# A change to a kernel

A Trainium2 kernel in raw Bass. Each change is traced through the code before it is run; then its result is given, and at the end why.

## The inputs

From the reference program:

~~~python
D_MODEL = 1024
BATCH = 1
SEQ = 512
DEPTH = 1
RWKV_HEADS = 8
RWKV_HEAD_DIM = 64
RWKV_DIM = RWKV_HEADS * RWKV_HEAD_DIM
RWKV_W_LORA = 64
RWKV_A_LORA = 64
RWKV_G_LORA = 128
RWKV_GN_EPS = 64e-5
MLA_HEADS = 8
MLA_Q_LORA = 256
MLA_KV_LORA = 128
MLA_NOPE_DIM = 64
MLA_ROPE_DIM = 32
MLA_V_DIM = 64
MLA_DIM = MLA_HEADS * MLA_V_DIM
ROPE_BASE = 10000.0
DIFF_HEADS = 4
DIFF_QK_DIM = 64
DIFF_V_DIM = 2 * DIFF_QK_DIM
DIFF_DIM = DIFF_HEADS * DIFF_V_DIM
REL_BUCKETS = 32
REL_MAX_DISTANCE = 128
D_FF = 2816
CONV_WIDTH = 3
N_BRANCHES = 3
Q_BLOCK = 128
NORM_EPS = 1e-6
RWKV_COLS = 3 * RWKV_DIM + RWKV_W_LORA + RWKV_A_LORA + RWKV_G_LORA
MLA_COLS = MLA_Q_LORA + MLA_KV_LORA + MLA_ROPE_DIM
DIFF_COLS = 2 * (DIFF_HEADS * 2 * DIFF_QK_DIM) + DIFF_DIM
GATE_COLS = N_BRANCHES * D_MODEL
IN_COLS = RWKV_COLS + MLA_COLS + DIFF_COLS + GATE_COLS
IN_SPLITS = (RWKV_COLS, RWKV_COLS + MLA_COLS, RWKV_COLS + MLA_COLS + DIFF_COLS)
DEPTH_2 = 2
HEAD_DIM = 64
NSA_HEADS = 8
def setup_inputs(seed=0):
    out = dict(first_inputs(seed))
    for name, value in second_inputs(seed + 1).items():
        if name != "x":
            out[name + "_2"] = value
    return out
def setup_inputs(seed=0):
    import zlib
    import numpy as np
    out = dict(_drawn_inputs(seed))
    spreads = {}
    factors = {'b_gate': 2.701,
     'rwkv_w2': 42.75,
     'rwkv_a0': 5.14,
     'rwkv_k_k': 21.028,
     'rwkv_k_a': 3.632,
     'rwkv_ln_w': 15.892,
     'rwkv_ln_b': 42.897,
     'mla_q_norm': 8.0,
     'mla_kv_norm': 8.0,
     'diff_subln': 12.096,
     'ffn_conv_b': 12.802,
     'cmp_pe_2': 8.0,
     'gm_ln_g_2': 4.086,
     'gm_ln_b_2': 4.77,
     'gm_bs_2': 3.224,
     'norm_ffn': 5.568}
    for name, (base, spread) in spreads.items():
        noise = np.random.default_rng([zlib.crc32(name.encode()), seed]).standard_normal(out[name].shape)
        drawn = base * np.exp(spread * noise) if base else spread * noise
        out[name] = jnp.asarray(drawn.astype(out[name].dtype))
    for name, factor in factors.items():
        out[name] = (out[name] * factor).astype(out[name].dtype)
    return out
~~~

## The kernel

This version passes the check below. Parts that the changes do not touch are left out, as marked.

~~~python
import math
from contextlib import ExitStack
from itertools import chain
import numpy as np
import concourse.bass as bass
from concourse import mybir
F32 = mybir.dt.float32
F32R = mybir.dt.float32r
BF16 = mybir.dt.bfloat16
I32 = mybir.dt.int32
ALU = mybir.AluOpType
ACT = mybir.ActivationFunctionType
AX = mybir.AxisListType.X
MUL, ADD, SUB, MAX = ALU.mult, ALU.add, ALU.subtract, ALU.max
T = 512
D = 1024
DFF = 2816
NEG = -1e30
NST = 5
NWS = 3
HID = 11
def c128(start):
    return np.arange(start, start + 128)
# ... lines 24 to 50 left out
    def tables(pos):
        ang = pos.astype(np.float32)[None, :] * inv[p % 32][:, None]
        return np.cos(ang.astype(np.float64)), sgn * np.sin(ang.astype(np.float64))
# ... lines 54 to 60 left out
def offsets(sizes):
    at, off = 0, {}
    for k, n in sizes:
        off[k] = (at, n)
        at += n
    return off, at
VECS = [("norm_mix", "norm_mix", (0,), 8), ("b_gate", "b_gate", (0,), 24), ("mu", "rwkv_mu", (0,), 14),
# ... lines 68 to 77 left out
    def activation(self, *a, **kw):
        return lambda eng: eng.activation(*a, **kw)
    def tensor_tensor(self, *a, **kw):
        return lambda eng: eng.tensor_tensor(*a, **kw)
    def tensor_scalar(self, *a, **kw):
        return lambda eng: eng.tensor_scalar(*a, **kw)
    def scalar_tensor_tensor(self, *a, **kw):
        return lambda eng: eng.scalar_tensor_tensor(*a, **kw)
    def tensor_reduce(self, *a, **kw):
        return lambda eng: eng.tensor_reduce(*a, **kw)
    def reciprocal(self, *a, **kw):
        return lambda eng: eng.reciprocal(*a, **kw)
    def memset(self, *a, **kw):
        return lambda eng: eng.memset(*a, **kw)
    def tensor_copy(self, *a, **kw):
        return lambda eng: eng.tensor_copy(*a, **kw)
    def tensor_tensor_scan(self, *a, **kw):
        return lambda eng: eng.tensor_tensor_scan(*a, **kw)
    def matmul(self, *a, **kw):
        return lambda eng: eng.matmul(*a, **kw)
    def transpose(self, *a, **kw):
        return lambda eng: eng.transpose(*a, **kw)
QUEUED = Queued()
class Prog:
    ENG = ("pe", "act", "dve", "pool", "sp")
    def __init__(self, nc, ctx):
        self.nc = nc
        self.q = {e: [] for e in self.ENG}
        self.sem = {e: ctx.enter_context(nc.semaphore("s_" + e)) for e in self.ENG}
        self.n = {e: 0 for e in self.ENG}
        self.seen = {e: {} for e in self.ENG}
        self.ctx = ctx
        self.bank_free = [[] for _ in range(8)]
        self.banks = list(range(8))
        self.loads = []
    def semaphore(self, name):
        return self.ctx.enter_context(self.nc.semaphore(name))
    def wait(self, e, toks):
        for tok in toks:
            if tok is None:
                continue
            if isinstance(tok, list):
                self.wait(e, tok)
                continue
            sem, v = tok
            if self.seen[e].get(id(sem), 0) < v:
                self.seen[e][id(sem)] = v
                self.q[e].append(lambda eng, sem=sem, v=v: eng.wait_ge(sem, v))
    def emit(self, e, toks, fn, inc=True):
        self.wait(e, toks)
        fn = fn(QUEUED)
        if inc:
            self.n[e] += 1
            sem = self.sem[e]
            self.q[e].append(lambda eng: fn(eng).then_inc(sem, 1))
            return (sem, self.n[e])
        self.q[e].append(fn)
    def now(self, e):
        return (self.sem[e], self.n[e])
    def act(self, fn, *toks, alone=False):
        return self.emit("act", [None if alone else self.now("act"), *toks], fn)
    def dve(self, fn, *toks, alone=False):
        return self.emit("dve", [None if alone else self.now("dve"), *toks], fn)
    def pool(self, fn, *toks, alone=False):
        return self.emit("pool", [None if alone else self.now("pool"), *toks], fn)
    def pe(self, fn, *toks, inc=False):
        return self.emit("pe", toks, fn, inc)
    def load(self, out, src, *toks, e="sp"):
        sem = self.semaphore(f"d{len(self.loads)}")
        self.wait(e, toks)
        self.q[e].append(lambda eng: eng.dma_start(out, src).then_inc(sem, 16))
        self.loads.append((sem, 16))
        return (sem, 16)
    def barrier(self):
        toks = [self.now(x) for x in ("pe", "act", "dve", "pool")]
        for e in ("pe", "act", "dve", "pool"):
            self.wait(e, toks)
        return toks
    def bank(self):
        b = self.banks.pop(0)
        return Bank(self, b)
class Bank:
    def __init__(self, k, b):
        self.k, self.b, self.ap = k, b, k.psum[b]
        self.first = True
    def mm(self, out, lhsT, rhs, start, stop, *toks, inc=False):
        toks = list(toks)
        if self.first:
            toks.append(self.k.bank_free[self.b])
            self.first = False
        return self.k.pe(lambda e: e.matmul(out, lhsT, rhs, start=start, stop=stop, skip_group_check=True), *toks, inc=inc)
    def tr(self, out, in_, ident, *toks, inc=False):
        toks = list(toks)
        if self.first:
            toks.append(self.k.bank_free[self.b])
            self.first = False
        return self.k.pe(lambda e: e.transpose(out, in_, ident), *toks, inc=inc)
    def free(self, *toks):
        self.k.bank_free[self.b] = list(toks)
        self.k.banks.append(self.b)
class Weights:
    def __init__(self, k, plan, stage, wh, wl):
# ... lines 180 to 186 left out
        self.dsem = [k.semaphore(f"w{i}") for i in range(NST)]
        self.stage_free = [[] for _ in range(NST)]
        self.split_free = [[] for _ in range(NWS)]
        self.ready = {}
        self.at = None
    def _is_raw(self, n):
        return self.plan[n] if self.plan is not None else self.raw[n]
# ... lines 194 to 221 left out
    def _load(self, n, sem, dst):
        self.k.q["sp"].append(lambda eng: eng.dma_start(dst, self.k.wdram[n]).then_inc(sem, 16))
    def block(self, spec, raw=False):
# ... lines 225 to 233 left out
        cols = slice(j * 128, j * 128 + 128)
        if raw:
            return self.stage[n % NST][:, cols], tok
        return self.wh[w][:, cols], self.wl[w][:, cols], tok
    def wide(self, spec, n512=True):
        assert len(self.specs) % 4 == 0
        name, idx, rows, cols = spec
        for j in range(4):
            h, l, tok = self.block((name, idx, rows, cols[j * 128:(j + 1) * 128]))
            if j == 0:
                h0, l0 = h, l
        w = self.ready[self.cur][0]
        o = (len(self.specs) % 8 or 8) * 128 - 512
        return self.wh[w][:, o:o + 512], self.wl[w][:, o:o + 512], tok
    def slab(self, name, idx, row, col):
        assert self.last()
        for j in range(8):
            _, tok = self.block((name, idx, c128(row), c128(col + 128 * j)), raw=True)
        return self.stage[self.cur % NST], tok
    def used(self, tok):
        n = self.cur
        if self.raw[n]:
            self.stage_free[n % NST] = [tok]
        else:
            self.split_free[self.ready[n][0]] = [tok]
    def last(self):
        return len(self.specs) % 8 == 0
    def pad(self):
        while len(self.specs) % 8:
            self.specs.append(None)
class Arena:
    def __init__(self, base, at, cols):
        self.base, self.at, self.end = base, at, cols
    def t(self, cols):
        a = self.at
        self.at += cols
        assert self.at <= self.end, (self.at, self.end)
        return self.base[:, a:a + cols]
    def ts(self, n, cols):
        return [self.t(cols) for _ in range(n)]
def fe(spec_cols, name, idx, kt, mt_rows=None):
    return [(name, idx, c128(k * 128) if mt_rows is None else mt_rows[k * 128:(k + 1) * 128], spec_cols) for k in range(kt)]
def finish(steps):
    while True:
        try:
            next(steps)
        except StopIteration as e:
            return e.value
def alternate(*gens):
    gens = list(gens)
    while gens:
        for g in list(gens):
            if next(g, gens) is gens:
                gens.remove(g)
            else:
                yield
class Net:
    def __init__(self, k, W, mem):
        self.k, self.W, self.m = k, W, mem
        self.kc, self.vec = mem["kc"], mem["vec"]
        self.X = [mem["X"][:, t * T:(t + 1) * T] for t in range(8)]
        self.HH = [mem["HH"][:, t * T:(t + 1) * T] for t in range(8)]
        self.HL = [mem["HL"][:, t * T:(t + 1) * T] for t in range(8)]
        self.AH = [mem["AH"][:, t * T:(t + 1) * T] for t in range(12)]
        self.YR = [mem["YR"][:, t * T:(t + 1) * T] for t in range(8)]
        self.AL = [mem["AL"][:, t * T:(t + 1) * T] for t in range(12)]
    def C(self, name, a=0, b=None):
        at, n = self.m["koff"][name]
        return self.kc[:, at + a:at + (n if b is None else b)]
    def V(self, name, i):
        at, n = self.m["voff"][name]
        assert i < n
        return self.vec[:, at + i:at + i + 1]
    def linear(self, *a):
        return finish(self.linear_steps(*a))
    def linear_steps(self, specs, hi, lo, ready):
# ... lines 310 to 322 left out
    def finish_slab(self):
        if not self.W.last():
            self.W.used(self.k.now("pe"))
            self.W.pad()
    def split(self, src, hi, lo, *toks):
        k = self.k
        a = k.act(lambda e: e.activation(hi, src, ACT.Copy), *toks, alone=True)
        return k.dve(lambda e: e.tensor_tensor(lo, src, hi.bitcast(F32), SUB), a, *toks, alone=True)
    def sums_start(self, tmp=None):
        self.ss = dict(b=self.k.bank(), tmp=tmp or self.m["nrm"][0:2], held=None, n=0, pe=[None, None])
    def _sums_mm(self, stop):
        s, k = self.ss, self.k
        sq, tok, i = s["held"]
        s["pe"][i % 2] = s["b"].mm(s["b"].ap, self.C("ones"), sq, i == 0, stop, tok, inc=True)
    def sums_add(self, x, tok):
        s, k = self.ss, self.k
        i = s["n"]
        s["n"] += 1
        sq = s["tmp"][i % 2]
        if s["held"] is not None:
            self._sums_mm(False)
        a = k.act(lambda e: e.activation(sq, x, ACT.Square), tok, s["pe"][i % 2])
        s["held"] = (sq, a, i)
    def sums_end(self, dim, eps, out, *toks):
        k, b = self.k, self.ss["b"]
        self._sums_mm(True)
        v = k.dve(lambda e: e.tensor_scalar(out, b.ap, 1.0 / dim, float(eps), MUL, ADD), k.now("pe"), *toks)
        b.free(v)
        a = k.act(lambda e: e.activation(out, out, ACT.Sqrt), v)
        return k.dve(lambda e: e.reciprocal(out, out), a)
    def rstd(self, tiles, dim, eps, tmp, out, *toks):
        self.sums_start(tmp)
        for x in tiles:
            self.sums_add(x, list(toks))
        return self.sums_end(dim, eps, out)
    def norm_split(self, src, gain, rs, tmp, hi, lo, tok, shift=None):
        k = self.k
        pe = k.now("pe")
        n, used, out, held = len(tmp), {}, [], None
        def rest(s, i, a):
            if shift is None:
                v = k.dve(lambda e: e.tensor_tensor(lo[i], s, hi[i].bitcast(F32), SUB), a)
            else:
                v = k.dve(lambda e: e.scalar_tensor_tensor(lo[i], s, shift(i), hi[i].bitcast(F32), ADD, SUB), a)
            out.append(v)
        for i, x in enumerate(src):
            s = tmp[i % n]
            v = k.dve(lambda e: e.scalar_tensor_tensor(s, x, gain(i), rs, MUL, MUL), tok, pe)
            if held:
                rest(*held)
            if shift is None:
                a = k.act(lambda e: e.activation(hi[i], s, ACT.Copy), v, alone=True)
            else:
                a = k.act(lambda e: e.activation(hi[i], s, ACT.Identity, bias=shift(i)), v, alone=True)
            held = (s, i, a)
        rest(*held)
        return out
    def softmax_exp(self, s, P, st, tok, p_free):
        k = self.k
        v = k.dve(lambda e: e.tensor_reduce(st[:, 0:1], s, AX, MAX, negate=True), tok, p_free, alone=True)
        return k.act(lambda e: e.activation(P, s, ACT.Exp, bias=st[:, 0:1], accum_out=st[:, 1:2]), v, alone=True)
    def softmax_factor(self, st, tok, gate=None):
        k = self.k
        v = k.dve(lambda e: e.reciprocal(st[:, 2:3], st[:, 1:2]), tok, alone=True)
        if gate is None:
            return st[:, 2:3]
        k.dve(lambda e: e.tensor_scalar(st[:, 3:4], st[:, 2:3], gate, None, MUL))
        return st[:, 3:4]
    def pipeline(self, items, stages, offsets):
        n = len(items)
        for step in range(n + offsets[-1]):
            for s in range(len(stages)):
                if 0 <= step - offsets[s] < n:
                    stages[s](items[step - offsets[s]])
            yield
    def causal_mm(self, b, i, q, kk, tok):
        n = (i + 1) * 128
        b.mm(b.ap[:, 0:n], q[:, i * 128:n], kk[:, 0:n], True, False, tok)
        return b.mm(b.ap[:, n - 128:n], self.m["identb"], self.m["causalb"], False, True, inc=True)
    def turn(self, P, nk, PT, tok, pt_free, rows=128):
        k = self.k
        b = k.bank()
        for kt in range(nk):
            last = b.tr(b.ap[0:rows, kt * 128:(kt + 1) * 128], P[:, kt * 128:kt * 128 + rows], self.C("ident"), tok, inc=kt == nk - 1)
        a = k.act(lambda e: e.activation(PT[0:rows, 0:nk * 128], b.ap[0:rows, 0:nk * 128], ACT.Copy), last, pt_free, alone=True)
        b.free(a)
        return a, last
    def ffn(self, up, down, act_tile, resid, ready, fill=iter(()), every=1):
        k, W = self.k, self.W
        for half in range(2):
            done_before = k.now("pe")
            ready2 = []
            for j in range(HID):
                g = half * HID + j
                bg, tg = self.linear(fe(c128(g * 128), *up, 8), self.HH, self.HL, ready)
                if g % every == 0:
                    next(fill, None)
                bv, tv = self.linear(fe(c128(DFF + g * 128), *up, 8), self.HH, self.HL, ready)
                f, tok = act_tile(g, bg, tg, bv, tv)
                ready2.append(self.split(f, self.AH[j], self.AL[j], tok, done_before))
# ... lines 423 to 426 left out
            for m in range(8):
                specs = [(down[0], down[1], c128((half * HID + j) * 128), c128(m * 128)) for j in range(HID)]
                b, t = self.linear(specs, self.AH, self.AL, ready2)
                r = resid(m, b, t)
                b.free(r)
# ... lines 432 to 434 left out
def rwkv(net, A, oR, ready):
    k, W, C, V = net.k, net.W, net.C, net.V
    EH = math.exp(-0.5)
    w2a2, g2, wa, gs = A.ts(4, 512)
    tw = k.load(w2a2, k.dram["w2a2"], e="pool")
    tg = k.load(g2, k.dram["g2"], e="pool")
    raw = A.ts(2, 513)
    for r in raw:
        k.dve(lambda e, r=r: e.memset(r[:, 0:1], 0.0))
    for n in ("w0", "a0", "k_a"):
        at, nc = net.m["voff"][n]
        h = net.vec[:, at:at + nc]
        k.dve(lambda e, h=h: e.tensor_scalar(h, h, 0.5, None, MUL))
    names = ["ld", "L", "c", "ci", "cp", "a", "kk", "kn", "sq", "bb", "At", "Bt", "Kt", "Rt", "bon", "G", "Bk", "Kk"]
    HT, NC = 256, 4
    def v3(a):
        return a.rearrange("p (c t) -> p c t", c=NC)
    def bc(m):
        return m.unsqueeze(1).to_broadcast([128, NC, 64])
    def stream(raw):
        last = {}
        def own(*es):
            return [last.get(e) for e in es]
        def act(fn, *toks):
            last["act"] = k.act(fn, own("act"), *toks, alone=True)
            return last["act"]
        def dve(fn, *toks):
            last["dve"] = k.dve(fn, own("dve"), *toks, alone=True)
            return last["dve"]
        def proj(col_tile, out, *toks):
            b, t = net.linear(fe(c128(col_tile * 128), "w_in", (0,), 8), net.HH, net.HL, ready)
            a = act(lambda e: e.activation(raw[:, 1:513], b.ap, ACT.Copy), t, own("dve"), k.boot)
            b.free(a)
            dve(lambda e: e.tensor_tensor(out, raw[:, 0:512], raw[:, 1:513], SUB), a, *toks)
            return dve(lambda e: e.scalar_tensor_tensor(out, out, V("mu", col_tile), raw[:, 1:513], MUL, ADD))
        def mm(b, out, lhsT, rhs, *toks):
            last["pe"] = b.mm(out, lhsT, rhs, True, True, *toks, inc=True)
            return last["pe"]
        def pairs(b, lhsT, rhs, *toks, rhs_fixed=None):
            for c in range(NC):
                cc = slice(64 * c, 64 * c + 64)
                for p in range(2):
                    rows = slice(64 * p, 64 * p + 64)
                    r = rhs_fixed[rows, :] if rhs_fixed is not None else rhs[rows, cc]
                    last["pe"] = b.mm(b.ap[rows, cc], lhsT[rows, cc], r, True, True, *toks, inc=(p == 1 and c == NC - 1)) or last.get("pe")
            return last["pe"]
        def copy_out(b, dst, tok):
            a = act(lambda e: e.activation(dst, b.ap[:, 0:HT], ACT.Copy), tok, own("pe", "dve"))
            b.free(a)
            return a
        def masked(b, dst, mask, tok):
            v = dve(lambda e: e.tensor_tensor(v3(dst), v3(b.ap[:, 0:HT]), bc(C(mask)), MUL), tok, own("pe", "act"))
            b.free(v)
            return v
        def run(hps, rkv, tiles, S, U):
            rt5, kt5, vt5 = rkv
            for hp in hps:
                for i, dst in enumerate(rkv):
                    proj(4 * i + hp, dst, own("pe", "act"))
                    yield
                tS = dve(lambda e: e.memset(S, 0.0), own("pe"))
                for half in range(2):
                    yield from part(hp, slice(HT * half, HT * half + HT), rkv, tiles, S, U, tS)
                    tS = last["dve"]
        def part(hp, hs, rkv, tiles, S, U, tS):
# ... lines 500 to 523 left out
            t = dve(lambda e: e.tensor_scalar(s["kk"], kt_, V("k_k", hp), None, MUL))
            a = act(lambda e: e.activation(s["sq"], s["kk"], ACT.Square), t)
            b = k.bank()
            t = mm(b, b.ap[:, 0:HT], C("bones"), s["sq"], a)
            yield
            a = act(lambda e: e.activation(s["sq"], b.ap[:, 0:HT], ACT.Sqrt), t)
            b.free(a)
            dve(lambda e: e.tensor_scalar(s["sq"], s["sq"], 1e-12, None, MAX), a)
            dve(lambda e: e.reciprocal(s["sq"], s["sq"]))
            dve(lambda e: e.tensor_tensor(s["kk"], s["kk"], s["sq"], MUL))
            yield
            dve(lambda e: e.tensor_scalar(s["kn"], s["a"], 1.0, V("k_a", hp), SUB, MUL), ta)
# ... lines 536 to 543 left out
            t = dve(lambda e: e.tensor_tensor(s["Rt"], s["c"], rt, MUL))
            tb = dve(lambda e: e.scalar_tensor_tensor(s["sq"], rt, V("r_k", hp), s["kn"], MUL, MUL))
            b = k.bank()
            t1 = pairs(b, s["Bt"], s["At"], t)
# ... lines 548 to 570 left out
            b = k.bank()
            t1 = mm(b, b.ap[:, 0:HT], C("bones"), s["sq"], tb)
            v = dve(lambda e: e.tensor_tensor(s["bon"], b.ap[:, 0:HT], vt, MUL), t1)
            b.free(v)
# ... lines 575 to 594 left out
            def off_diagonal(m, *toks):
                return dve(lambda e: e.tensor_tensor(v3(s["NTm"]), v3(s["NT"]), bc(C(f"u{m}")), MUL), *toks)
            t = off_diagonal(2, own("pe"))
            for m in (2, 4, 8, 16, 32):
# ... lines 599 to 606 left out
                if m < 32:
                    b2 = k.bank()
                    t2 = pairs(b2, s["XT"], s["Gm"])
                    v = dve(lambda e, b2=b2: e.tensor_tensor(s["X"], s["X"], b2.ap[:, 0:HT], SUB), t2)
                    b2.free(v)
                tx = dve(lambda e, b1=b1: e.tensor_tensor(s["XT"], s["XT"], b1.ap[:, 0:HT], SUB), t1, own("pe"))
# ... lines 613 to 658 left out
            yield
            a = act(lambda e: e.activation(s["sq"], s["y"], ACT.Square), v)
            b = k.bank()
            t1 = mm(b, b.ap[:, 0:HT], C("bones"), s["sq"], a)
            v = dve(lambda e: e.tensor_scalar(s["sq"], b.ap[:, 0:HT], 1.0 / 64, 64e-5, MUL, ADD), t1)
            b.free(v)
            yield
            a = act(lambda e: e.activation(s["sq"], s["sq"], ACT.Sqrt), v)
            dve(lambda e: e.reciprocal(s["sq"], s["sq"]), a)
            dve(lambda e: e.tensor_tensor(s["y"], s["y"], s["sq"], MUL))
            yield
            dve(lambda e: e.tensor_scalar(s["y"], s["y"], V("ln_w", hp), V("ln_b", hp), MUL, ADD))
            dve(lambda e: e.tensor_tensor(s["y"], s["y"], s["bon"], ADD))
            dve(lambda e: e.tensor_tensor(oR[hp][:, hs], s["y"], s["G"], MUL))
            yield
        return act, proj, run
    act, proj, run = stream(raw[0])
    t = proj(12, wa, k.now("dve"))
    twa = act(lambda e: e.activation(wa[0:64, :], wa[0:64, :], ACT.Tanh), t)
    t = proj(13, gs)
    tgs = act(lambda e: e.activation(gs, gs, ACT.Sigmoid), t)
    k.wait("act", [k.now("dve")])
    runs = [r((2 * i, 2 * i + 1), A.ts(3, 512), A.ts(18, HT), A.t(64), A.t(64))
            for i, r in enumerate((run, stream(raw[1])[2]))]
    for n in range(10 ** 6):
        for r in list(runs):
            if (r is runs[0] or n >= SKEW) and next(r, runs) is runs:
                runs.remove(r)
        if not runs:
            break
        yield
    net.finish_slab()
def rope(net, tab_c, tab_s, perm, src_bank, tok, x, out, tmp, n=512, scale=1.0, free=None):
    k = net.k
    a = k.act(lambda e: e.activation(x, src_bank.ap[:, 0:n], ACT.Copy, scale=scale), tok, free or [k.now("dve"), k.now("pe")], alone=True)
    src_bank.free(a)
    b = k.bank()
    t = b.mm(b.ap[:, 0:n], perm, x, True, True, a, inc=True)
    v = k.dve(lambda e: e.tensor_tensor(tmp, b.ap[:, 0:n], tab_s, MUL), t, free)
    b.free(v)
    v = k.dve(lambda e: e.tensor_tensor(x, x, tab_c, MUL), a, t)
    if out is None:
        return v
    return k.dve(lambda e: e.tensor_tensor(out, x, tmp, ADD))
def mla(net, A, oM, ready):
    k, W, C, V = net.k, net.W, net.C, net.V
    m = net.m
    base = 1792
    cq, ckv = A.ts(2, 512), A.t(512)
    for i, dst in enumerate(cq + [ckv]):
        b, t = net.linear(fe(c128(base + i * 128), "w_in", (0,), 8), net.HH, net.HL, ready)
        a = k.act(lambda e, b=b, dst=dst: e.activation(dst, b.ap, ACT.Copy), t)
        b.free(a)
    cosT, sinT = A.ts(2, 512)
    ang, tmp, t2, kr, tr = m["nrm"][1:6]
    posi = tmp.bitcast(I32)
    tp = k.load(posi, k.dram["pos"].partition_broadcast(128), e="pool")
    k.dve(lambda e: e.tensor_copy(ang, posi), tp)
    k.dve(lambda e: e.tensor_scalar(ang, ang, C("invf"), None, MUL))
    PI2 = [6.28125, 0.0019350051879882812, 3.0198e-07]
    PI2[2] = 2 * math.pi - PI2[0] - PI2[1]
    kf, ki = t2, tmp.bitcast(I32)
    for out, shift in ((sinT, 0.0), (cosT, math.pi / 2)):
        k.dve(lambda e, shift=shift: e.tensor_scalar(kf, ang, 1.0 / (2 * math.pi), shift / (2 * math.pi), MUL, ADD), k.now("act"))
        k.dve(lambda e: e.tensor_copy(ki, kf))
        k.dve(lambda e: e.tensor_copy(kf, ki))
        k.dve(lambda e, out=out: e.scalar_tensor_tensor(out, kf, -PI2[0], ang, MUL, ADD))
        k.dve(lambda e, out=out: e.scalar_tensor_tensor(out, kf, -PI2[1], out, MUL, ADD))
        k.dve(lambda e, out=out: e.scalar_tensor_tensor(out, kf, -PI2[2], out, MUL, ADD))
        if shift:
            k.dve(lambda e, out=out, shift=shift: e.tensor_scalar(out, out, shift, None, ADD))
        v = k.dve(lambda e, out=out: e.tensor_scalar(out, out, math.pi, -math.pi, ALU.min, MAX))
        a = k.act(lambda e, out=out: e.activation(out, out, ACT.Sin), v)
    tcs = k.dve(lambda e: e.tensor_scalar(sinT, sinT, C("sgn1"), None, MUL), a)
    kcols = np.tile(np.arange(base + 384, base + 416), 4)
    b, t = net.linear(fe(kcols, "w_in", (0,), 8), net.HH, net.HL, ready)
    rope(net, cosT, sinT, C("perm32"), b, t, tmp, kr, tr)
    rs = t2
    mh, ml = m["MH"], m["ML"]
    t = net.rstd(cq, 256, 1e-6, (tmp, tr), rs, k.now("act"), k.now("dve"))
    tq = net.norm_split(cq, lambda i: V("q_norm", i), rs, (tmp, tr), mh[0:2], ml[0:2], t)
    t = net.rstd([ckv], 128, 1e-6, (tmp, tr), rs, k.now("act"), k.now("dve"))
    tn = net.norm_split([ckv], lambda i: V("kv_norm", i), rs, (tmp, tr), mh[2:3], ml[2:3], t)[0]
    qT, kT = [A.t(512) for _ in range(8)], [A.t(512) for _ in range(8)]
    scale = 96 ** -0.5
    for t4 in range(4):
        cols = np.concatenate([np.arange(h * 96, h * 96 + 64) for h in (2 * t4, 2 * t4 + 1)])
        b, t = net.linear(fe(cols, "mla_w_uq", (0,), 2), mh[0:2], ml[0:2], tq)
        for p in range(2):
            a = k.act(lambda e, b=b, p=p, q=qT[2 * t4 + p]: e.activation(q[0:64, :], b.ap[64 * p:64 * p + 64, :], ACT.Copy, scale=scale), t)
        b.free(a)
    for t2_ in range(2):
        cols = np.concatenate([np.arange(h * 96 + 64, h * 96 + 96) for h in range(4 * t2_, 4 * t2_ + 4)])
        b, t = net.linear(fe(cols, "mla_w_uq", (0,), 2), mh[0:2], ml[0:2], tq)
        rope(net, cosT, sinT, C("perm32"), b, t, tmp, None, tr, scale=scale)
        for r in range(4):
            rows = slice(32 * r, 32 * r + 32)
            k.dve(lambda e, rows=rows, q=qT[4 * t2_ + r]: e.tensor_tensor(q[64:96, :], tmp[rows, :], tr[rows, :], ADD))
    for t4 in range(4):
        cols = np.concatenate([np.arange(h * 128, h * 128 + 64) for h in (2 * t4, 2 * t4 + 1)])
        b, t = net.linear(fe(cols, "mla_w_ukv", (0,), 1), mh[2:3], ml[2:3], tn)
        for p in range(2):
            a = k.act(lambda e, b=b, p=p, q=kT[2 * t4 + p]: e.activation(q[0:64, :], b.ap[64 * p:64 * p + 64, :], ACT.Copy), t)
            k.act(lambda e, q=kT[2 * t4 + p]: e.activation(q[64:96, :], kr[64:96, :], ACT.Copy), k.now("dve"))
        b.free(a)
    vcols = np.concatenate([np.arange(h * 128 + 64, h * 128 + 128) for h in range(8)])
    Vt = A.ts(4, 512)
    wide(net, [("mla_w_ukv", (0,), c128(0), vcols)], mh[2:3], ml[2:3], Vt, tn)
    net.finish_slab()
    heads = [dict(q=qT[h][0:96, :], k=kT[h][0:96, :], V=[v[:, 64 * h:64 * h + 64] for v in Vt], h=h) for h in range(8)]
    ready2 = k.barrier()
    Pb, PTb, st = m["nrm"][0:5], [cosT, sinT, cq[0], cq[1], ckv], A.ts(NB, 4)
    pf, ptf = [None] * NB, [None] * NB
    items = [dict(hd=hd, i=i, n=4 * hd["h"] + i) for hd in heads for i in range(4)]
    def s1(it):
        it["b"] = k.bank()
        it["t1"] = net.causal_mm(it["b"], it["i"], it["hd"]["q"], it["hd"]["k"], ready2)
    def s2(it):
        j, n = it["n"] % NB, (it["i"] + 1) * 128
        P = it["P"] = Pb[j][:, 0:n]
        it["te"] = net.softmax_exp(it["b"].ap[:, 0:n], P, st[j], it["t1"], pf[j])
        it["b"].free(it["te"])
    def s2b(it):
        P, f = it["P"], net.softmax_factor(st[it["n"] % NB], it["te"])
        it["t2"] = k.dve(lambda e: e.tensor_scalar(P, P, f, None, MUL))
    def s3(it):
        j = it["n"] % NB
        it["PT"] = PTb[j]
        it["t3"], pf[j] = net.turn(it["P"], it["i"] + 1, it["PT"], it["t2"], ptf[j])
    obank = [None]
    def s4(it):
        h, i = it["hd"]["h"], it["i"]
        if h % 2 == 0 and i == 0:
            obank[0] = k.bank()
        o = obank[0]
        out = o.ap[64 * (h % 2):64 * (h % 2) + 64, i * 128:(i + 1) * 128]
        for kt in range(i + 1):
            t = o.mm(out, it["hd"]["V"][kt], it["PT"][:, kt * 128:(kt + 1) * 128], kt == 0, kt == i, it["t3"], inc=kt == i)
        ptf[it["n"] % NB] = t
        if h % 2 == 1 and i == 3:
            a = k.act(lambda e, dst=oM[h // 2], o=o: e.activation(dst, o.ap, ACT.Copy), t)
            o.free(a)
    yield from net.pipeline(items, [s1, s2, s2b, s3, s4], OFFSETS)
def wide_steps(net, specs, hi, lo, tok, n=512):
    k, W = net.k, net.W
    banks = [k.bank() for _ in range(4)]
    for i, s in enumerate(specs):
        wh, wl, tw = W.wide(s)
        end = i == len(specs) - 1
        for tb in range(4):
            b, tt = banks[tb], slice(tb * 128, tb * 128 + 128)
            b.mm(b.ap[:, 0:n], hi[i][:, tt], wh[:, 0:n], i == 0, False, tw, tok[i] if isinstance(tok, list) else tok)
            b.mm(b.ap[:, 0:n], lo[i][:, tt], wh[:, 0:n], False, False)
# ... lines 812 to 816 left out
    return banks, t
def wide(net, specs, hi, lo, dst, tok, evac=None, n=512):
    k = net.k
    banks, t = finish(wide_steps(net, specs, hi, lo, tok, n))
    for tb in range(4):
        b = banks[tb]
        if evac is None:
            a = k.act(lambda e, b=b, tb=tb: e.activation(dst[tb], b.ap, ACT.Copy), t, k.now("dve"))
            b.free(a)
        else:
            b.free(evac(tb, b, t))
    return k.now("act")
SKEW = 0
SIDE = 100
NB = 5
OFFSETS = (0, 1, 2, 4, 5)
DIFF_OFFSETS = (0, 1, 2, 4, 5)
OFF = [0, 128, 384, 768]
def rel_bias(net, A, bias):
    k = net.k
    NC = 1280
# ... lines 838 to 866 left out
def diff(net, A, oD, bias, ready):
    k, W, C, V = net.k, net.W, net.C, net.V
    base = 1792 + 416
    lt = A.t(4)
    lam = A.t(4)
# ... lines 872 to 880 left out
    nlam = lam[:, 0:1]
    qT, kT, Vt = A.ts(4, 512), A.ts(4, 512), A.ts(4, 512)
    for i, dst in enumerate(qT + kT):
        b, t = net.linear(fe(c128(base + i * 128), "w_in", (0,), 8), net.HH, net.HL, ready)
        a = k.act(lambda e, b=b, dst=dst, i=i: e.activation(dst, b.ap, ACT.Copy, scale=0.125 if i < 4 else 1.0), t)
        b.free(a)
    wide(net, [("w_in", (0,), c128(kk * 128), np.arange(base + 1024, base + 1536)) for kk in range(8)], net.HH, net.HL, Vt, ready)
    ready2 = k.barrier()
    NB = 4
    Pb, PTb, st = A.ts(2 * NB, 512), A.ts(NB, 512), A.ts(2 * NB, 4)
    pf, ptf = [None] * NB, [None] * NB
    items = [dict(h=h, i=i, n=4 * h + i) for h in range(4) for i in range(4)]
    def s1(it):
        h, i = it["h"], it["i"]
        it["b"], it["t"] = [], []
        for mp in range(2):
            rows = slice(64 * mp, 64 * mp + 64)
            b = k.bank()
            it["b"].append(b)
            it["t"].append(net.causal_mm(b, i, qT[h][rows, :], kT[h][rows, :], ready2))
    def s2(it):
        h, i, j = it["h"], it["i"], it["n"] % NB
        n = (i + 1) * 128
        for mp in range(2):
            P, b = Pb[2 * j + mp][:, 0:n], it["b"][mp]
            v = k.dve(lambda e: e.tensor_tensor(P, b.ap[:, 0:n], bias[h][:, OFF[i]:OFF[i] + n], ADD), it["t"][mp], pf[j], alone=True)
            b.free(v)
            it["v", mp] = v
        for mp in range(2):
            P = Pb[2 * j + mp][:, 0:n]
            it["te", mp] = net.softmax_exp(P, P, st[2 * j + mp], it["v", mp], None)
    def s2b(it):
        j, n = it["n"] % NB, (it["i"] + 1) * 128
        P0, P1 = (Pb[2 * j + mp][:, 0:n] for mp in range(2))
        f0 = net.softmax_factor(st[2 * j], it["te", 0])
        f1 = net.softmax_factor(st[2 * j + 1], it["te", 1], gate=nlam)
        k.dve(lambda e: e.tensor_scalar(P0, P0, f0, None, MUL))
        it["t2"] = k.dve(lambda e: e.scalar_tensor_tensor(P0, P1, f1, P0, MUL, ADD))
        it["P"] = P0
    def s3(it):
        j = it["n"] % NB
        it["PT"] = PTb[j]
        it["t3"], pf[j] = net.turn(it["P"], it["i"] + 1, it["PT"], it["t2"], ptf[j])
    obank = [None]
    def s4(it):
        h, i = it["h"], it["i"]
        if i == 0:
            obank[0] = k.bank()
        o = obank[0]
        for kt in range(i + 1):
            t = o.mm(o.ap[:, i * 128:(i + 1) * 128], Vt[kt][:, h * 128:h * 128 + 128], it["PT"][:, kt * 128:(kt + 1) * 128],
                     kt == 0, kt == i, it["t3"], inc=kt == i)
        ptf[it["n"] % NB] = t
        if i == 3:
            o.free(k.act(lambda e, o=o, h=h: e.activation(oD[h], o.ap, ACT.Copy), t, alone=True))
    yield from net.pipeline(items, [s1, s2, s2b, s3, s4], DIFF_OFFSETS)
def diff_norm(net, oD, tmp, rs):
    k = net.k
    for x in oD:
        t = net.rstd([x], 128, 1e-5, tmp, rs)
        k.dve(lambda e, x=x: e.tensor_tensor(x, x, rs, MUL), t)
        k.dve(lambda e, x=x: e.tensor_scalar(x, x, net.V("subln", 0), 0.8, MUL, MUL))
        yield
def merge_first(net, A, oAll, ready, fill):
    k, W, C, V = net.k, net.W, net.C, net.V
    base = 1792 + 416 + 1536
    rdy = [net.split(oAll[j], net.AH[j], net.AL[j]) for j in range(8)]
    mg, nrm = A.ts(8, 512), net.m["nrm"]
    gt, seen = nrm[3:5], [None, None]
    side = diff_norm(net, oAll[8:12], nrm[0:2], nrm[2])
    for br, nm in enumerate(("w_branch_rwkv", "w_branch_mla", "w_branch_diff")):
        for m in range(8):
            b, t = net.linear(fe(c128(base + br * 1024 + m * 128), "w_in", (0,), 8), net.HH, net.HL, ready)
            g = gt[m % 2]
            a = k.act(lambda e: e.activation(g, b.ap, ACT.Sigmoid, bias=V("b_gate", br * 8 + m)), t, seen[m % 2], alone=True)
            b.free(a)
            hs = slice(4 * br, 4 * br + 4)
            b, t = net.linear(fe(c128(m * 128), nm, (0,), 4), net.AH[hs], net.AL[hs], rdy[hs])
            v = k.dve(lambda e: e.tensor_tensor(g if br else mg[m], g, b.ap, MUL), t, a)
            b.free(v)
# ... lines 961 to 969 left out
def project_back(net, mg, name, idx, into):
    k = net.k
    pe = k.now("pe")
    rdy = [net.split(mg[m], net.HH[m], net.HL[m], k.now("dve"), pe) for m in range(8)]
    net.sums_start()
    for m in range(8):
        b, t = net.linear(fe(c128(m * 128), name, idx, 8), net.HH, net.HL, rdy)
        v = k.dve(into(m, b), t)
        b.free(v)
        net.sums_add(net.X[m], v)
    net.finish_slab()
def first_block(net):
    k, V, C, X = net.k, net.V, net.C, net.X
    nrm = net.m["nrm"]
    net.sums_start()
    for x, t in zip(X, net.m["x_in"]):
        net.sums_add(x, t)
    t = net.sums_end(D, 1e-6, nrm[2])
    ready = net.norm_split(X, lambda i: V("norm_mix", i), nrm[2], nrm[3:6], net.HH, net.HL, t)
    k.barrier()
    o = net.m["arena"]().ts(12, 512)
    bias = net.m["arena"](net.m["ncols"] - 4 * 1280).ts(4, 1280)
    fill = modulation(net, 0, net.m["cs"], net.m["x_room"]().ts(4, 1024), "sp")
    A = net.m["arena"](4 * T)
    gb = rel_bias(net, A, bias)
# ... lines 995 to 1009 left out
    for i in range(8):
        k.wait("dve", [k.load(X[i], k.dram["xT"][i], k.now("pe"), k.now("pool"))])
    fill1 = modulation(net, 1, net.m["cs"], net.m["arena"]().ts(2, 1024) + net.m["arena"](8 * T).ts(2, 1024), "pool")
    merge_first(net, net.m["arena_a"](12 * T), o[0:4] + o[8:12] + o[4:8], ready, fill1)
    k.barrier()
    A = net.m["arena_a"](12 * T)
    t = net.sums_end(D, 1e-6, nrm[2])
    ready = net.norm_split(X, lambda i: V("norm_ffn", i), nrm[2], nrm[3:6], net.HH, net.HL, t)
    u = [A.t(514) for _ in range(4)]
    cv = [A.t(512) for _ in range(4)]
    for x in u:
        k.dve(lambda e, x=x: e.memset(x[:, 0:2], 0.0))
    def act_tile(g, bg, tg, bv, tv):
        par = 2 * (g % 2)
        vs = []
        for j, (b, t, col) in enumerate(((bg, tg, g), (bv, tv, 22 + g))):
            x, y = u[par + j], cv[par + j]
            k.act(lambda e: e.activation(x[:, 2:514], b.ap, ACT.Copy), t, k.now("dve"), alone=True)
            a = k.act(lambda e: e.activation(y, b.ap, ACT.Identity, scale=V("cw2", col), bias=V("cb", col)), alone=True)
            b.free(a)
# ... lines 1030 to 1038 left out
def final_norm(net, gain, then):
    k, V, X = net.k, net.V, net.X
    rs = net.m["nrm"][2]
    t = net.sums_end(D, 1e-6, rs)
    net.sums_start()
    for i in range(8):
        v = k.dve(lambda e, i=i: e.scalar_tensor_tensor(X[i], X[i], V(gain, i), rs, MUL, MUL), t, k.now("act"))
        then(X[i], v)
def modulation(net, l, cs, buf, queue):
    k, V = net.k, net.V
    b = k.bank()
    acc, slab = buf[0:2], buf[2:4]
    sems = [k.semaphore(f"ada{l}{i}") for i in range(2)]
    slots = [(jg, i) for jg in range(9) for i in range(8)]
    def fetch(n):
        jg, i = slots[n]
        src = k.dram["ada"][l, i * 128:(i + 1) * 128, jg * 1024:(jg + 1) * 1024]
        sem, dst = sems[n % 2], slab[n % 2]
        k.q[queue].append(lambda eng: eng.dma_start(dst, src).then_inc(sem, 16))
    free = [k.now("pe"), k.now("pe")]
    k.wait(queue, [k.now(e) for e in ("pe", "act", "dve", "pool")])
    fetch(0)
    fetch(1)
    for n, (jg, i) in enumerate(slots):
        w, ac, c = slab[n % 2], acc[jg % 2], cs[:, i:i + 1]
        tok = (sems[n % 2], 16 * (n // 2 + 1))
        if i == 0:
            v = a = k.act(lambda e: e.activation(ac, w, ACT.Copy, scale=c), tok, net.m["tcs"], free[jg % 2], alone=True)
        else:
            a = k.act(lambda e: e.activation(w, w, ACT.Copy, scale=c), tok, alone=True)
            v = k.pool(lambda e: e.tensor_tensor(ac, ac, w, ADD), v, a)
        if n + 2 < len(slots):
# ... lines 1071 to 1086 left out
def adanorm(net, mod, sub):
    k, X, nrm = net.k, net.X, net.m["nrm"]
    t = net.sums_end(D, 1e-6, nrm[2])
    return net.norm_split(X, lambda i: mod[:, 72 + 8 * sub + i:73 + 8 * sub + i], nrm[2], nrm[3:6], net.HH, net.HL, t,
                          shift=lambda i: mod[:, 24 * sub + i:24 * sub + i + 1])
def swiglu(net, l, sub, which, fill):
# ... lines 1093 to 1095 left out
    ready = adanorm(net, mod, sub)
    f = net.m["arena_a"](12 * T).ts(3, 512)
    def act_tile(g, bg, tg, bv, tv):
        y = f[g % 3]
        a = k.act(lambda e: e.activation(y, bg.ap, ACT.Silu), tg, k.now("dve"), alone=True)
        bg.free(a)
        v = k.dve(lambda e: e.tensor_tensor(y, y, bv.ap, MUL), a, tv, alone=True)
        bv.free(v)
        return y, v
# ... lines 1105 to 1107 left out
def mixer(net, l):
    k, W, C, V, X = net.k, net.W, net.C, net.V, net.X
    mod, nrm = net.m["mod"][l], net.m["nrm"]
    nm = ("mix_w_in_2", (l,))
    k.barrier()
    A = net.m["arena"]()
    A.ts(8, 512)
    yT = net.m["arena"](net.m["ncols"] - 4 * T).ts(4, 512)
    cs2 = A.t(1024)
    trope = k.load(cs2, k.dram["rope2"], e="pool")
    cos2, sin2 = cs2[:, 0:512], cs2[:, 512:1024]
    qT, (ks, kw), kvc, Vs = A.ts(4, 512), A.ts(2, 512), A.t(1024), A.ts(4, 512)
    pe_, w2, kcr, vcr, st = A.ts(2, 16), A.ts(2, 64), A.t(32), A.ts(2, 64), A.ts(NB, 4)
    h2, hT, tc = nrm[0], [nrm[1][:, 32 * i:32 * i + 32] for i in range(4)], nrm[1][:, 128:160]
    bs = [nrm[5][:, 128 * i:128 * i + 128] for i in range(4)]
    st2 = nrm[1][:, 160:176]
    Pb, room, PTb = (net.m["arena"](net.m["ncols"] - at * T).ts(n, 512) for at, n in ((23, NB), (18, 6), (12, NB)))
    assert A.at <= net.m["ncols"] - 23 * T
    w1 = [net.m["arena"](net.m["ncols"] - at * T).t(2048) for at in (23, 12)]
    tw1 = [[k.load(w1[j], k.dram["cw1"][l, j], e="pool"), k.load(pe_[j], k.dram["cpe"][l, j], e="pool"),
            k.load(w2[j], k.dram["cw2"][l, j], e="pool")] for j in range(2)]
    ready = adanorm(net, mod, 1)
    k.wait("dve", [trope])
    def steps(cols):
        return net.linear_steps(fe(cols, *nm, 8), net.HH, net.HL, ready)
    def lin(cols):
        return finish(steps(cols))
    x, tmp = nrm[0:2]
    turns = []
    turned = [[k.now("dve"), k.now("pe")]]
    def turn_last(*later):
        for a, kw in turns:
            turned[0] = rope(net, cos2, sin2, C("perm64"), *a, free=turned[0], **kw)
        turns[:] = later
    for i in range(4):
        b, t = lin(np.concatenate([np.arange(64 * i, 64 * i + 64), np.arange(64 * (i + 4), 64 * (i + 4) + 64)]))
        turn_last(((b, t, x, qT[i], tmp), dict(scale=0.125)))
    kv = 512
# ... lines 1146 to 1160 left out
    cols = np.concatenate([c128(kv + 3 * 128), c128(kv + 5 * 128), np.arange(1280, 1304), np.full(232, -1)])
    def ev(tb, b, t):
        a = k.act(lambda e: e.activation(Vs[tb][:, 0:256], b.ap[:, 0:256], ACT.Copy), t, k.now("dve"))
        return k.act(lambda e: e.activation(Vs[tb][:, 256:280], b.ap[:, 256:280], ACT.Sigmoid))
# ... lines 1165 to 1201 left out
    def s1(it):
        h, i = it["h"], it["i"]
        rows = slice(64 * (h // 4), 64 * (h // 4) + 64)
        q = qT[h % 4][rows, :]
        b = it["b"] = k.bank()
        if it["part"] == 0:
            b.mm(b.ap[:, 0:31], q[:, i * 128:(i + 1) * 128], kcr[rows, 0:31], True, False, ready2)
            it["t"] = b.mm(b.ap[:, 0:31], net.m["identb"], net.m["cmpb"][:, 32 * i:32 * i + 31], False, True, inc=True)
        else:
            it["t"] = net.causal_mm(b, i, q, (ks if it["part"] == 1 else kw)[rows, :], ready2)
    def s2(it):
        h, i, part = it["h"], it["i"], it["part"]
        j = it["n"] % NB
        n = 31 if part == 0 else (i + 1) * 128
        P = it["P"] = Pb[j][:, 0:max(n, 32)]
        it["te"] = net.softmax_exp(it["b"].ap[:, 0:n], P[:, 0:n], st[j], it["t"], pf[j])
        it["b"].free(it["te"])
    def s2b(it):
        h, i, part = it["h"], it["i"], it["part"]
        P = it["P"] if part else it["P"][:, 0:31]
        f = net.softmax_factor(st[it["n"] % NB], it["te"], gate=Vs[i][:, 256 + 3 * h + part:257 + 3 * h + part])
        if part == 0 and i == 0:
            it["t2"] = k.dve(lambda e: e.scalar_tensor_tensor(P, P, f, C("cmpmul", 0, 31), MUL, MUL))
        else:
            it["t2"] = k.dve(lambda e: e.tensor_scalar(P, P, f, None, MUL))
    def s3(it):
        j = it["n"] % NB
        it["PT"] = PTb[j]
        nk, rows = (1, 31) if it["part"] == 0 else (it["i"] + 1, 128)
        it["t3"], pf[j] = net.turn(it["P"], nk, it["PT"], it["t2"], ptf[j], rows=rows)
# ... lines 1232 to 1267 left out
    def gated():
        yield from gmlp(net, l, steps, yT, ready, room[0:4], room[4:6] + [cos2, sin2], kvc, bs, st2)
        free = [k.now("dve")]
        rdy = [net.split(yT[j], net.AH[8 + j], net.AL[8 + j], *free) for j in range(4)]
        yield from merge(1, "proj_b_2", None, net.AH[8:12], net.AL[8:12], rdy, nrm[0:2])
# ... lines 1273 to 1283 left out
def gmlp(net, l, steps, yT, ready, ug, vg, gw, bs, st):
    k, W, C = net.k, net.W, net.C
    nm = ("mix_w_in_2", (l,))
    nrm = net.m["nrm"]
    uv = 1304
    GC = math.sqrt(2.0 / math.pi)
    def inner(b, x, t):
        a = k.act(lambda e: e.activation(x, b.ap, ACT.Square), t, alone=True)
        k.dve(lambda e: e.tensor_scalar(x, x, 0.044715, 1.0, MUL, ADD), a, alone=True)
        return k.dve(lambda e: e.tensor_tensor(x, x, b.ap, MUL))
    def outer(b, x, v):
        a = k.act(lambda e: e.activation(x, x, ACT.Tanh, scale=GC), v, alone=True)
        v = k.dve(lambda e: e.scalar_tensor_tensor(x, x, 1.0, b.ap, ADD, MUL), a, alone=True)
        b.free(v)
# ... lines 1298 to 1314 left out
    def gates():
        for i in range(4):
            b, t = yield from steps(c128(uv + i * 128))
            v = inner(b, ug[i], t)
            yield
            outer(b, ug[i], v)
    def layer_norm():
        sq = nrm[4]
        sm, mn, va, rs = (st[:, 4 * i:4 * i + 4] for i in range(4))
# ... lines 1324 to 1358 left out
def second_block(net, fill):
    swiglu(net, 0, 0, 0, fill)
    for _ in fill:
        pass
    mixer(net, 0)
    swiglu(net, 0, 2, 1, fill)
    swiglu(net, 1, 0, 0, fill)
    mixer(net, 1)
    swiglu(net, 1, 2, 1, fill)
    outs = []
    final_norm(net, "final_g", lambda x, v: outs.append(net.k.load(net.k.dram["out"][len(outs)], x, v)))
    net.k.wait("sp", outs)
def build(nc, ctx, plan, drams, psum_names):
# ... lines 1372 to 1375 left out
    def sb(name, cols, dt=F32, at=None):
        off = sb_at[0] if at is None else at
        size = cols * (2 if dt == BF16 else 4)
        if at is None:
            sb_at[0] += (size + 31) // 32 * 32
        return nc.alloc_sbuf_tensor_at(name, [128, cols], dt, offset=off).ap()
# ... lines 1382 to 1389 left out
    mem["HH"], mem["HL"] = sb("HH", 8 * T, F32R), sb("HL", 8 * T, F32R)
# ... lines 1391 to 1395 left out
    base = (sb_at[0] + 31) // 32 * 32
# ... lines 1397 to 1406 left out
    MH, ML = sb("MH", 3 * T, F32R, at=m_at), sb("ML", 3 * T, F32R, at=m_at + 3 * T * 4)
# ... lines 1408 to 1413 left out
    k.psum = [ctx.enter_context(nc.psum_tensor(f"ps{i}_{psum_names}", [128, T], F32))[:, :] for i in range(8)]
    W = Weights(k, plan, stage, wh, wl)
    net = Net(k, W, mem)
# ... lines 1417 to 1430 left out
def const_sizes():
    return [(n, a.shape[1]) for n, a in const_table()[0].items()]
# ... lines 1433 to 1439 left out
        def play(name):
            def body(eng):
                for f in k.q[name]:
                    f(eng)
            return body
# ... lines 1445 to 1456 left out
        name, idx, rows, cols = s
# ... lines 1458 to 1487 left out
def kernel(**inputs):
# ... lines 1489 to 1491 left out
    def declare(nc, arrays):
        d = {n: nc.dram_tensor(n, v.shape, mybir.dt.from_np(v.dtype), kind="ExternalInput").ap() for n, v in arrays.items()}
        d["out"] = nc.dram_tensor("out", (8, 128, T), F32, kind="ExternalOutput").ap()
        return d
    dry = _bacc.Bacc("TRN2", target_bir_lowering=False, num_devices=1)
    W = program(dry, declare(dry, arrays), None, "dry")
# ... lines 1498 to 1504 left out
~~~

## The check

Each version is built for the chip and then run in the instruction-level simulator with its race detector on. The run must end, and the outputs must be finite and agree with the reference within bounds. A version can fail by a data race, a semaphore race, a deadlock, NaN or inf, wrong values, a read of memory that it has not written, or a refusal by the build. The simulator fills memory that was never written with NaN and refuses most reads of bytes that still belong to an earlier tile.

## Change 1, to the kernel above

~~~diff
--- before.py
+++ after.py
@@ -711,6 +711,13 @@
         b.free(a)
     cosT, sinT = A.ts(2, 512)
     ang, tmp, t2, kr, tr = m["nrm"][1:6]
+    sq = (m["nrm"][0], tr)
+    rs = kr
+    mh, ml = m["MH"], m["ML"]
+    t = net.rstd(cq, 256, 1e-6, sq, rs, k.now("act"), k.now("dve"))
+    tq = net.norm_split(cq, lambda i: V("q_norm", i), rs, sq, mh[0:2], ml[0:2], t)
+    t = net.rstd([ckv], 128, 1e-6, sq, rs)
+    tn = net.norm_split([ckv], lambda i: V("kv_norm", i), rs, sq, mh[2:3], ml[2:3], t)[0]
     posi = tmp.bitcast(I32)
     tp = k.load(posi, k.dram["pos"].partition_broadcast(128), e="pool")
     k.dve(lambda e: e.tensor_copy(ang, posi), tp)
@@ -730,15 +737,6 @@
         v = k.dve(lambda e, out=out: e.tensor_scalar(out, out, math.pi, -math.pi, ALU.min, MAX))
         a = k.act(lambda e, out=out: e.activation(out, out, ACT.Sin), v)
     tcs = k.dve(lambda e: e.tensor_scalar(sinT, sinT, C("sgn1"), None, MUL), a)
-    kcols = np.tile(np.arange(base + 384, base + 416), 4)
-    b, t = net.linear(fe(kcols, "w_in", (0,), 8), net.HH, net.HL, ready)
-    rope(net, cosT, sinT, C("perm32"), b, t, tmp, kr, tr)
-    rs = t2
-    mh, ml = m["MH"], m["ML"]
-    t = net.rstd(cq, 256, 1e-6, (tmp, tr), rs, k.now("act"), k.now("dve"))
-    tq = net.norm_split(cq, lambda i: V("q_norm", i), rs, (tmp, tr), mh[0:2], ml[0:2], t)
-    t = net.rstd([ckv], 128, 1e-6, (tmp, tr), rs, k.now("act"), k.now("dve"))
-    tn = net.norm_split([ckv], lambda i: V("kv_norm", i), rs, (tmp, tr), mh[2:3], ml[2:3], t)[0]
     qT, kT = [A.t(512) for _ in range(8)], [A.t(512) for _ in range(8)]
     scale = 96 ** -0.5
     for t4 in range(4):
@@ -747,6 +745,23 @@
         for p in range(2):
             a = k.act(lambda e, b=b, p=p, q=qT[2 * t4 + p]: e.activation(q[0:64, :], b.ap[64 * p:64 * p + 64, :], ACT.Copy, scale=scale), t)
         b.free(a)
+    for t4 in range(4):
+        cols = np.concatenate([np.arange(h * 128, h * 128 + 64) for h in (2 * t4, 2 * t4 + 1)])
+        b, t = net.linear(fe(cols, "mla_w_ukv", (0,), 1), mh[2:3], ml[2:3], tn)
+        for p in range(2):
+            a = k.act(lambda e, b=b, p=p, q=kT[2 * t4 + p]: e.activation(q[0:64, :], b.ap[64 * p:64 * p + 64, :], ACT.Copy), t)
+        b.free(a)
+    vcols = np.concatenate([np.arange(h * 128 + 64, h * 128 + 128) for h in range(8)])
+    Vt = A.ts(4, 512)
+    wide(net, [("mla_w_ukv", (0,), c128(0), vcols)], mh[2:3], ml[2:3], Vt, tn)
+    kcols = np.tile(np.arange(base + 384, base + 416), 4)
+    b, t = net.linear(fe(kcols, "w_in", (0,), 8), net.HH, net.HL, ready)
+    tkr = rope(net, cosT, sinT, C("perm32"), b, t, tmp, kr, tr)
+    for h in range(8):
+        if h % 2:
+            k.dve(lambda e, q=kT[h]: e.tensor_copy(q[64:96, :], kr[64:96, :]))
+        else:
+            k.act(lambda e, q=kT[h]: e.activation(q[64:96, :], kr[64:96, :], ACT.Copy), tkr, alone=True)
     for t2_ in range(2):
         cols = np.concatenate([np.arange(h * 96 + 64, h * 96 + 96) for h in range(4 * t2_, 4 * t2_ + 4)])
         b, t = net.linear(fe(cols, "mla_w_uq", (0,), 2), mh[0:2], ml[0:2], tq)
@@ -754,16 +769,6 @@
         for r in range(4):
             rows = slice(32 * r, 32 * r + 32)
             k.dve(lambda e, rows=rows, q=qT[4 * t2_ + r]: e.tensor_tensor(q[64:96, :], tmp[rows, :], tr[rows, :], ADD))
-    for t4 in range(4):
-        cols = np.concatenate([np.arange(h * 128, h * 128 + 64) for h in (2 * t4, 2 * t4 + 1)])
-        b, t = net.linear(fe(cols, "mla_w_ukv", (0,), 1), mh[2:3], ml[2:3], tn)
-        for p in range(2):
-            a = k.act(lambda e, b=b, p=p, q=kT[2 * t4 + p]: e.activation(q[0:64, :], b.ap[64 * p:64 * p + 64, :], ACT.Copy), t)
-            k.act(lambda e, q=kT[2 * t4 + p]: e.activation(q[64:96, :], kr[64:96, :], ACT.Copy), k.now("dve"))
-        b.free(a)
-    vcols = np.concatenate([np.arange(h * 128 + 64, h * 128 + 128) for h in range(8)])
-    Vt = A.ts(4, 512)
-    wide(net, [("mla_w_ukv", (0,), c128(0), vcols)], mh[2:3], ml[2:3], Vt, tn)
     net.finish_slab()
     heads = [dict(q=qT[h][0:96, :], k=kT[h][0:96, :], V=[v[:, 64 * h:64 * h + 64] for v in Vt], h=h) for h in range(8)]
     ready2 = k.barrier()
~~~

### Trace

1. The hunks in order.
 - Hunk 1 puts both latent normalisations before the angle code. `sq = (m["nrm"][0], tr)` is nrm[0] and nrm[5]. `rs = kr` is nrm[4]. Outputs are mh/ml 0..2. The first `rstd` keeps the tokens `k.now("act"), k.now("dve")`; the second has none.
 - Hunk 2 removes the kcols projection, its rope, and the old normalisations, which used `(tmp, tr)` and t2.
 - Hunk 3 places the k_nope projection, the wide V projection and the kcols rope after the q_nope loop. The kr copies into kT[64:96] now alternate between dve and act.
 - Hunk 4 removes the old k_nope, kr copies and wide V.

2. First `rstd` over cq. `sums_add` gives the Square of cq[0] into nrm[0] and of cq[1] into nrm[5], each waiting on the act and dve counts at entry. The matmul for each reads its square on a token. `sums_end` has dve write nrm[4] after `k.now("pe")`, then act Sqrt after v, then dve reciprocal after a. Can an earlier PE read of nrm[0] still be open? The last such use is the `sums_start` of the block norm; its `sums_end` waits on PE, and `k.barrier()` follows in `first_block`. This closes.

3. First `norm_split`, n = 2, src = cq, tmp = (nrm[0], nrm[5]). By hand:
 - i=0: D1 (dve) writes nrm[0]. Nothing is held. A1 (act Copy to hi[0]) waits D1, with `alone=True`.
 - i=1: D2 writes nrm[5], waiting D1. Then `rest(*held)` issues D3: `lo[0] = nrm[0] - hi[0]`, waiting A1 and D2. Then A2 (Copy to hi[1]) waits only v = D2.
 - End: `rest` issues D4, reading nrm[5] and hi[1], waiting A2 and D3.
 So D3 reads nrm[0] and D4 reads nrm[5], and no act instruction has waited for either.

4. Second `rstd([ckv], 128, 1e-6, sq, rs)`. `list(toks)` is empty. `sums_start` resets `pe=[None, None]` and n = 0, so `sq = s["tmp"][0]`, which is nrm[0]. The line is `a = k.act(lambda e: e.activation(sq, x, ACT.Square), tok, s["pe"][i % 2])`, with tok = [] and the other token None. `k.act` without `alone` adds only `self.now("act")`, which is A2. Call this A3: it writes nrm[0].
 Is A3 ordered after D3, which reads nrm[0]? A3 follows A2, and A2 follows D2. D2 precedes D3. The reverse order is also not enforced: D3 waits A1 and D2 only, nothing of A3.

5. Could another wait on the act queue supply that order? Between A2 and A3 the calls are `rest` (dve), `sums_start` (takes a bank, emits nothing) and `sums_add`. No `linear` or `block` call lies between, so no left-out weight code can put a wait on act. Earlier waits on act cannot name D3, as D3's count did not exist when they were emitted; A2 was emitted after D3 but names v, D2's count. The Square needs ckv, written by act itself, so no dve token comes from the source either. The matmul's bank token goes on PE, not act. The engines run independently and synchronise through semaphores only, as the Trainium skill's architecture overview states. D3 and A3 are on dve and act, so the write of nrm[0] and the read of nrm[0] are unordered. Both can become ready close together: D3 after D2 and A1, A3 after A2.

6. Does `diff_norm`, which also passes no token, show such a call can be sound? There nrm[0] is read by PE only, and the act Sqrt waits on a dve step that waited for PE, so the next Square is ordered. In mla a dve reader of the same buffer sits in between, and nothing carries its completion to act. The removed mla call passed `k.now("act"), k.now("dve")`; with `(tmp, tr)` that dve token named D4 and covered both reads. The edge left with those arguments.

7. Second `norm_split`: dve writes nrm[0] after tok and `pe`, after the matmul that read it. nrm[4] is rewritten by dve after its own reads in D1 and D2. Those close.

8. Angle code: the pool load into nrm[2] has no token, but the moved norms do not touch nrm[2], so no new pair arises. ang is nrm[1] and t2 nrm[3], both outside sq and rs.

9. Weight stream: counts within mla before `wide` were 24 + 8 + 8 + 4 + 4 = 48 and are now 24 + 8 + 4 = 36, both multiples of 4, so `assert len(self.specs) % 4 == 0` gets the same answer. With a start that is a multiple of 8, the offset after wide's four becomes 512 instead of 0, still inside 1024 columns. The body of `block` and part of `wide_steps` are left out, so their slab release is not judged. The dry run rebuilds the plan.

10. kr copies: `tkr` is the dve ADD that writes kr. The even-head act copies wait it, and the odd-head dve copies wait dve's own last count. Destination rows 64:96 are disjoint from the q[0:64] rows written earlier. The next writers of kr (Pb[4]) come after `k.barrier()`. The second rope's act write to tmp waits `k.now("dve")` and `k.now("pe")`, covering the first rope's reads. All SBUF fp32, legal on both engines. This closes.

11. Weighing: one fault, found in step 4: the ACT Square of ckv overwrites nrm[0] while the DVE subtraction for lo[0] may still read it. It is met early in mla, and the missing edge holds whatever the timing. Values could even come out right, but a race detector should report the pair. The rest closes or rests on left-out lines. The forecast is a data race.

Verdict before the run: it fails with a data race (chance of passing: 4 in 100).

### Result

The version failed with a data race.

~~~text
RaceCondition: Single-core race (core 0)
WRITE(nrm_60) without proper synchronization with prior op READ(nrm_60) which is DVE instruction #855, but this WRITE is only synchronized with DVE instructions through #854.
Prior Instruction I-8046 : DVE TensorTensor wait:S[s_act]>=396 out=[dt.float32r@ML_77_set:[[1536, 128], [1, 512]]] in=[dt.float32@nrm_60_set:[[3072, 128], [1, 512]], dt.float32@MH_76_set:[[1536, 128], [1, 512]]] op=AluOpType.subtract  update:S[s_dve]++1
Current Instruction I-2378 : ACT Activation wait:S[s_act]>=397 out=[dt.float32@nrm_60_set:[[3072, 128], [1, 512]]] in=[dt.float32@arena_72_set+7168:[[23424, 128], [1, 512]], 0, 1, 0] func=ActivationFunctionType.Square  update:S[s_act]++1
~~~

## Trying a fix

Step 4 found it. The prior READ of nrm_60, DVE #855 waiting s_act>=396 (A1), is D3; the current WRITE, the ACT Square waiting s_act>=397 (A2), is A3, which reaches DVE only through #854, D2. The second `rstd` must carry the dve count to that Square.

~~~diff
--- before.py
+++ after.py
@@ -717,5 +717,5 @@
     t = net.rstd(cq, 256, 1e-6, sq, rs, k.now("act"), k.now("dve"))
     tq = net.norm_split(cq, lambda i: V("q_norm", i), rs, sq, mh[0:2], ml[0:2], t)
-    t = net.rstd([ckv], 128, 1e-6, sq, rs)
+    t = net.rstd([ckv], 128, 1e-6, sq, rs, k.now("dve"))
     tn = net.norm_split([ckv], lambda i: V("kv_norm", i), rs, sq, mh[2:3], ml[2:3], t)[0]
     posi = tmp.bitcast(I32)
~~~

The token names D4, the last DVE instruction before the call, so the Square also waits for D3. `k.act` already adds the act count. D4 waits only for earlier act and dve work, so no cycle arises, and no space or weight count changes. The remaining risks are the left-out part of `wide_steps`, now that wide ends a slab at offset 512, and the placement of MH and ML, written earlier than before. Diff's wide calls already end slabs, which makes passing likely. Chance of passing: 90 in 100.

The patched version passed the check.

The run confirms that a dve token on the second `rstd` call removes the reported race and that no other fault shows in the simulator; the patched version was not run on a chip. The patch cures the fault and keeps the whole move. The Square has to wait for D3. Because `k.now("dve")` names D4's count, it waits for D4 too, which reads nrm[5] and which the Square into nrm[0] need not wait for. The forecast's risks in `wide_steps` and in the placement of MH and ML are guesses at left-out lines.

## Why change 1 failed

The deciding rule, that engines synchronise only through semaphores, is stated in the Trainium skill's architecture overview. Before the change, the ckv `rstd` call passed `k.now("act"), k.now("dve")`, and that DVE count covered both subtractions. On a chip the Square of ckv could overwrite nrm[0] while the subtraction reads it, spoiling `lo[0]`. Whether the timing would do so is not run.

The trace in hindsight. The forecast was right. Step 4 decided it, with step 3's order of DVE and ACT instructions, and step 5 ruled out another wait; these steps hold, and the message confirms the pair. The counts in step 9 recompute, with offsets 0 and 512 from a start that is a multiple of 8. Step 2's claim about the last use of nrm[0] rests on left-out lines of `first_block`. Step 9 leaves slab release open on left-out code; the patched version keeps the same order of projections, so its pass settles that doubt for the simulator and bears out what steps 8 and 10 closed. No second fault was named, and none showed.

To carry over. When one engine overwrites a scratch tile that another engine has read, check that the write is ordered, directly or through other waits, after the last of those reads. A wait that reaches only an earlier instruction of the reading engine, as A2's wait for D2 does here, does not cover a later read.
